# A change to a kernel

A Trainium2 kernel in raw Bass. Each change is traced through the code before it is run; then its result is given, and at the end why.

## The inputs

From the reference program:

~~~python
D_MODEL = 1024
BATCH = 1
SEQ = 512
DEPTH = 2
GRID_W = 64
CTX_LEN = 256
N_MIXERS = 4
KIND_POOL = 0
KIND_CONV = 1
KIND_MLA = 2
KIND_DIFF = 3
ATTN_KINDS = (KIND_MLA, KIND_DIFF)
Q_BLOCK = 128
ROPE_BASE = 10000.0
NORM_EPS = 1e-6
D_FF = 4 * D_MODEL
POOL_WINDOWS = (2, 4, 8, 16)
POOL_GROUP = D_MODEL // len(POOL_WINDOWS)
CONV_WIDTH = 3
MLA_HEADS = D_MODEL // 128
MLA_NOPE = 128
MLA_ROPE = 64
MLA_V = 128
MLA_Q_LORA = 3 * D_MODEL // 8
MLA_KV_LORA = D_MODEL // 4
MLA_SCALE = (MLA_NOPE + MLA_ROPE) ** -0.5
DIFF_HEADS = D_MODEL // 128
DIFF_HEAD_DIM = D_MODEL // (2 * DIFF_HEADS)
DIFF_SCALE = DIFF_HEAD_DIM ** -0.5
kernel_name = "hybrid_interleaved_diffusion_trunk"
_drawn_inputs = setup_inputs
def setup_inputs(seed: int = 0) -> dict:
    key = jax.random.key(seed)
    k = jax.random.split(key, 24)
    def nrm(i, shape, scale):
        return jax.random.normal(k[i], shape, jnp.float32) * scale
    n_pool = len(range(KIND_POOL, DEPTH, N_MIXERS))
    n_conv = len(range(KIND_CONV, DEPTH, N_MIXERS))
    n_mla = len(range(KIND_MLA, DEPTH, N_MIXERS))
    n_diff = len(range(KIND_DIFF, DEPTH, N_MIXERS))
    D = D_MODEL
    return dict(
        x=nrm(0, (BATCH, SEQ, D), 1.0),
        c=nrm(1, (BATCH, D), 1.0),
        ctx=nrm(2, (BATCH, CTX_LEN, D), 1.0),
        c_ctx=nrm(3, (D,), 1.0),
        ada_w=nrm(4, (DEPTH, D, 6 * D), 0.5 * D ** -0.5),
        ada_b=nrm(5, (DEPTH, 6 * D), 0.02),
        norm_g=1.0 + nrm(6, (DEPTH, 4, D), 0.05),
        ffn_w1=nrm(7, (DEPTH, D, D_FF), D ** -0.5),
        ffn_w2=nrm(8, (DEPTH, D_FF, D), D_FF ** -0.5),
        pool_w=nrm(9, (n_pool, len(POOL_WINDOWS), POOL_GROUP, POOL_GROUP), POOL_GROUP ** -0.5),
        pool_scale=1.0 + nrm(10, (n_pool, D), 0.1),
        conv_in_w=nrm(11, (n_conv, D, 3 * D), D ** -0.5),
        conv_w=nrm(12, (n_conv, CONV_WIDTH, D), CONV_WIDTH ** -0.5),
        conv_out_w=nrm(13, (n_conv, D, D), D ** -0.5),
        mla_w_down=nrm(14, (n_mla, D, MLA_Q_LORA + MLA_KV_LORA + MLA_ROPE), D ** -0.5),
        mla_g_q=1.0 + nrm(15, (n_mla, MLA_Q_LORA), 0.05),
        mla_g_kv=1.0 + nrm(16, (n_mla, MLA_KV_LORA), 0.05),
        mla_w_uq=nrm(17, (n_mla, MLA_Q_LORA, MLA_HEADS * (MLA_NOPE + MLA_ROPE)), MLA_Q_LORA ** -0.5),
        mla_w_ukv=nrm(18, (n_mla, MLA_KV_LORA, MLA_HEADS * (MLA_NOPE + MLA_V)), MLA_KV_LORA ** -0.5),
        mla_w_o=nrm(19, (n_mla, MLA_HEADS * MLA_V, D), (MLA_HEADS * MLA_V) ** -0.5),
        diff_w_qkv=nrm(20, (n_diff, D, 3 * D), D ** -0.5),
        diff_lambda=nrm(21, (n_diff, 4, DIFF_HEAD_DIM), 0.1),
        diff_g_subln=1.0 + nrm(22, (n_diff, 2 * DIFF_HEAD_DIM), 0.05),
        diff_w_o=nrm(23, (n_diff, D, D), D ** -0.5),
    )
def setup_inputs(seed=0):
    import zlib
    import numpy as np
    out = dict(_drawn_inputs(seed))
    spreads = {}
    factors = {}
    for name, (base, spread) in spreads.items():
        noise = np.random.default_rng([zlib.crc32(name.encode()), seed]).standard_normal(out[name].shape)
        drawn = base * np.exp(spread * noise) if base else spread * noise
        out[name] = __import__('jax').numpy.asarray(drawn.astype(out[name].dtype))
    for name, factor in factors.items():
        out[name] = (out[name] * factor).astype(out[name].dtype)
    return out
~~~

## The kernel

This version passes the check below. Parts that the changes do not touch are left out, as marked.

~~~python
from contextlib import ExitStack
import concourse.bass as bass
from concourse import mybir
F32 = mybir.dt.float32
F32R = mybir.dt.float32r
ALU = mybir.AluOpType
ACT = mybir.ActivationFunctionType
P = 128
D = 1024
NC = D // P
T = 512
NT = T // P
H = D // 2
Q = D // 4
FF = 4096
EPS = 1e-6
WINDOWS = (2, 4, 8, 16)
GROUPS = len(WINDOWS)
BAND_GROUP = 2
BAND_CHUNK = 2 * BAND_GROUP
BAND = P + WINDOWS[-1]
PAD = WINDOWS[BAND_GROUP - 1] // 2
UK, UN = 4, 512
QUARTERS = 4
QF = FF // QUARTERS
Q_UNITS = 8
POOL_U = 0
FFN_U = (1, 1 + 4 * Q_UNITS + 16)
CONV_U = 1 + 4 * Q_UNITS
OUT_U = CONV_U + 12
UNITS = FFN_U[1] + 4 * Q_UNITS
RAW_SLOTS, W_SLOTS = 2, 3
CV_GROUPS = (0, 1, 3, 4)
CV_COLS = (0, 256, 128, 384)
FIRST_UNITS = (FFN_U[0], CONV_U, FFN_U[1])
FFN_P = (0, 24)
CONV_P, OUT_P = 16, 22
LAST_PAIRS = {1: (FFN_P[0] + 14, FFN_P[0] + 15), 2: (OUT_P, OUT_P + 1), 3: (FFN_P[1] + 14, FFN_P[1] + 15)}
SHIFT_M, SCALE_M, GATE_M, SHIFT_F, SCALE_F, GATE_F = range(6)
PRE = ([(s, c) for c in range(4) for s in (SCALE_M, SHIFT_M)] + [(GATE_M, c) for c in range(4)]
       + [(s, c) for c in range(4) for s in (SCALE_F, SHIFT_F)])
PRE_GATE, PRE_F = 8, 12
SUMS = [(2 * c, 2 * c + 1) for c in range(4)] + [(PRE_GATE + c,) for c in range(4)] + [(PRE_F + 2 * c, PRE_F + 2 * c + 1) for c in range(4)]
PRE_SLOTS = (4, 5, 0, 1, 2, 3, 6, 0, 1, 2, 3, 6, 7, 8, 1, 2, 3, 7, 8, 2)
LATER_SEGS = ((0, GATE_F), (1, SCALE_M), (1, SHIFT_M), (1, GATE_M), (1, SCALE_F), (1, SHIFT_F), (1, GATE_F))
ADA_SLOTS = 3
LATER_AT = [4 + i for i in range(24)] + [28, 28, 29, 29, 30, 30, 35, 35] + [36 + i // 2 for i in range(16)] + [52 + i for i in range(8)]
ROW_AT_UNIT = [LATER_AT[NC * s + NC - 1] + 1 for s in range(len(LATER_SEGS))]
ROW_AT = {LATER_AT[NC * s + NC - 1] + 1: s for s in range(len(LATER_SEGS))}
V_SHIFT, V_SCALE, V_FSHIFT, V_FSCALE, V_G, V_FG, V_CONV, V_END = 0, 8, 16, 24, 32, 40, 48, 72
ADA_BANK = 2
TURN_AT = (6, 10)
BANKS = ((0, 1, 4, 5), (2, 3, 6, 7))
def banks(p):
    first = 0 if p < CONV_P or p >= FFN_P[1] else 1
    return BANKS[first if p % 2 == 0 else 1 - first]
def trunk(nc, x, c, ada_w, ada_b, norm_g, ffn_w1, ffn_w2, pool_w, pool_scale, conv_in_w, conv_w, conv_out_w, out):
    with ExitStack() as ctx:
        def sb(name, shape, dt=F32, stack=ctx):
            return stack.enter_context(nc.sbuf_tensor(name, shape, dt))
        def sem(name):
            return ctx.enter_context(nc.semaphore(name))
        xs = sb("xs", [P, NT, D])
        y = sb("y", [P, NT * D])
        in_hi = sb("in_hi", [P, NC, T], F32R)
        in_lo = sb("in_lo", [P, NC, T], F32R)
# ... lines 67 to 81 left out
        w_hi, w_lo = w_parts[:, :, 0, :], w_parts[:, :, 1, :]
# ... lines 83 to 102 left out
        ps = ctx.enter_context(nc.psum_tensor("ps", [P, 8, T], F32))
        rows_dram = nc.dram_tensor("rows_dram", (len(LATER_SEGS), D), F32, kind="Internal").ap()
# ... lines 105 to 112 left out
        ada_rows_sb, silu_wide = cu, cu[:, :, Q:2 * Q].rearrange("p s (k m) -> p s k m", k=NC)
        junk = work
        SH, TMP, SH_F, TMP_F, A, A_F, A_BY_W = (mod[:, i, :] for i in range(7))
        c_in, vec_in, row_in, out_done = sem("c_in"), sem("vec_in"), sem("row_in"), sem("out_done")
        x_in = [sem(f"x_in{j}") for j in range(NT)]
        raw_in = [sem(f"raw_in{s}") for s in range(RAW_SLOTS)]
        pre_in = [sem(f"pre_in{s}") for s in range(9)]
        ada_in = [sem(f"ada_in{s}") for s in range(ADA_SLOTS)]
        bias_in = [sem(f"bias_in{s}") for s in range(2)]
        g_in = sem("g_in")
        ones_ready, ident_zero, ident_ready, eps_ready, picks_step = sem("ones_ready"), sem("ident_zero"), sem("ident_ready"), sem("eps_ready"), sem("picks_step")
        zero_ready, wide_zero, gate_g_zero, gate_g_in = sem("zero_ready"), sem("wide_zero"), sem("gate_g_zero"), sem("gate_g_in")
        gate_bias = sem("gate_bias")
        pads_ready, row_spread, row_wide = sem("pads_ready"), sem("row_spread"), sem("row_wide")
        bands_one, bands_step, ends_copied, ends_ready = sem("bands_one"), sem("bands_step"), sem("ends_copied"), sem("ends_ready")
        vec_turned, vec_ready = sem("vec_turned"), sem("vec_ready")
        exp_ready, silu_step, silu_ready = sem("exp_ready"), sem("silu_step"), sem("silu_ready")
        x0_sq, x0_rms, x0_rcp, xn_ready = sem("x0_sq"), sem("x0_rms"), sem("x0_rcp"), sem("xn_ready")
        xn_turned, xn_copied = sem("xn_turned"), sem("xn_copied")
        two_step, four_step, windowed = sem("two_step"), sem("four_step"), sem("windowed")
        ada_done, ada_row, ada_turned, cols_read, mod_step = sem("ada_done"), sem("ada_row"), sem("ada_turned"), sem("cols_read"), sem("mod_step")
        scale_ready = sem("scale_ready")
        pool_h, pool_diff, d_hi, d_lo = sem("pool_h"), sem("pool_diff"), sem("d_hi"), sem("d_lo")
        pool_done, gate_sums = sem("pool_done"), sem("gate_sums")
        y0_sq, y0_copied, y0_gated, y0_sum, y0_rms, y0_rcp = sem("y0_sq"), sem("y0_copied"), sem("y0_gated"), sem("y0_sum"), sem("y0_rms"), sem("y0_rcp")
        x1_new, x1_sq, x1_rms, x1_rcp, x1_norm = sem("x1_new"), sem("x1_sq"), sem("x1_rms"), sem("x1_rcp"), sem("x1_norm")
        x1_turned, xt_copied, f_made, f_hi, f_lo = sem("x1_turned"), sem("xt_copied"), sem("f_made"), sem("f_hi"), sem("f_lo")
        ada_used, sum_zero, row_summed, row_made, row_out = sem("ada_used"), sem("sum_zero"), sem("row_summed"), sem("row_made"), sem("row_out")
        gate_in, a_in, sh_in = sem("gate_in"), sem("a_in"), sem("sh_in")
        w_hi_ready, w_lo_ready, unit_done, bank_done = sem("w_hi_ready"), sem("w_lo_ready"), sem("unit_done"), sem("bank_done")
        relu_done, hid_hi, hid_sq, hid_lo = sem("relu_done"), sem("hid_hi"), sem("hid_sq"), sem("hid_lo")
        y_sum, y_sq, y_eps, y_rms, y_rcp = sem("y_sum"), sem("y_sq"), sem("y_eps"), sem("y_rms"), sem("y_rcp")
        v_ready, x_new, x_sq, x_rms, x_rcp = sem("v_ready"), sem("x_new"), sem("x_sq"), sem("x_rms"), sem("x_rcp")
        h_scaled, h_full, h_turned, h_hi, h_lo = sem("h_scaled"), sem("h_full"), sem("h_turned"), sem("h_hi"), sem("h_lo")
        c_copied, cu_ready, cu_pad = sem("c_copied"), sem("cu_ready"), sem("cu_pad")
        z_mid, z_left, z_ready = sem("z_mid"), sem("z_left"), sem("z_ready")
        gated, g_hi, g_lo = sem("gated"), sem("g_hi"), sem("g_lo")
        block = ctx.enter_context(nc.Block())
        def raw_value(u):
            n = 0
            for v in range(u % RAW_SLOTS, u + 1, RAW_SLOTS):
                n += 32 if CONV_U <= v < OUT_U and (v - CONV_U) // 2 in CV_GROUPS else 16
            return n
        def raw_cols(u, cols=slice(0, UN)):
            return raw[:, u % RAW_SLOTS, :].rearrange("p (k n) -> p k n", k=UK)[:, :, cols]
        def w_rows(w):
            return w.rearrange("(k p) n -> p k n", p=P)
        def ada_rows(layer):
            return ada_w[layer].rearrange("(p k) n -> p k n", k=NC)
        def pre_slot(i):
            slot = (raw[:, 1, :], ada_raw[:, 0:2, :].rearrange("p a d -> p (a d)"),
                    ada_sum[:, :, :].rearrange("p a d -> p (a d)"), mod_rows[:, :, :].rearrange("p a d -> p (a d)"),
                    y[:, 0:2 * D], y[:, 2 * D:4 * D], raw[:, 0, :],
                    win[:, 0:4, :].rearrange("p a t -> p (a t)"), win[:, 4:8, :].rearrange("p a t -> p (a t)"))[PRE_SLOTS[i]]
            return slot.rearrange("p (k n) -> p k n", k=NC)
        def pre_value(i):
            return 16 * PRE_SLOTS[:i + 1].count(PRE_SLOTS[i])
        def sums_of(i):
            return next(n for n, pair in enumerate(SUMS) if i in pair)
        def sums_bank(n):
            return ADA_BANK + n % 2
        def is_gate(n):
            return 4 <= n < 8
        def cols_value(n):
            return n + 1 if n < 4 else 4 if n < 8 else n - 3
        def quarter(n):
            return slice(n * Q, (n + 1) * Q)
        def pool_banks(g):
            return ps[:, 0:2, :].rearrange("p a (t n) -> p (a t) n", n=Q)
        def window_bank(n):
            return (6, 7, 4, 5)[n - BAND_CHUNK]
        def bank(p, m):
            return ps[:, banks(p)[m], :]
        def done_value(p, m):
            for first, second in LAST_PAIRS.values():
                if p == first:
                    return 4 * first + 2 * m + 1
                if p == second:
                    return 4 * first + 2 * m + 2
            return 4 * p + m + 1
        def wait_unit(eng, u):
            if u == POOL_U:
                eng.wait_ge(pool_done, GROUPS)
            elif u == 2:
                eng.wait_ge(unit_done, 2)
            elif u == 3:
                eng.wait_ge(bank_done, done_value(0, 3))
            elif (u - 1) % 2 == 0:
                eng.wait_ge(unit_done, (u - 1) // 2 + 1)
            else:
                eng.wait_ge(bank_done, done_value((u - 1) // 2, 3))
        def hid(layer, q, n):
            return (layer * QUARTERS + q) * NC + n
        def y_value(layer, q, h, t):
            first = (layer * QUARTERS + q) * 2 * NT
            return first + (2 * t + h if q == QUARTERS - 1 else h * NT + t) + 1
        def half(h):
            return slice(h * H, (h + 1) * H)
        def toks(t, n=1):
            return slice(t * P, (t + n) * P)
        def tile_value(b, t):
            return (b - 1) * NT + t + 1
        def half_value(b, h, t):
            return (b - 1) * 2 * NT + 2 * t + h + 1
        def turn_bank(b, t):
            return banks(LAST_PAIRS[b][0])[(0, 0, 2, 0)[t]]
        def y_half(b, t, h):
            if b == 2:
                return bank(LAST_PAIRS[2][h], t)
            return y_tok[:, t, half(h)]
        def stat(b, t, k):
            return st[:, b, t, k:k + 1]
        def wait_pos(eng, s, value):
            if value > 0:
                eng.wait_ge(s, value)
        FIRST_TURNED = ((0, 0), (0, 2), (1, 0), (0, 3), (1, 2), (0, 1), (1, 3), (1, 1))
        FIRST_COPIED = ((0, 2), (0, 3), (1, 2), (1, 3))
        FIRST_MADE = ((0, 0), (1, 0), (0, 1), (1, 1), 2, 3)
        FIRST_BANK = {(0, 0): 6, (1, 0): 6, (0, 1): 6, (0, 2): 7, (0, 3): 7, (1, 2): 7, (1, 3): 7, (1, 1): 7}
        def first_part(side, pair):
            return (slice(None), slice(2 * pair, 2 * pair + 2), toks(2 * side, 2))
        def first_turn(side, pair):
            return ps[:, FIRST_BANK[side, pair], :].rearrange("p (n t) -> p n t", n=2)
        def edges(w):
            return [(t, t + w // 2) for t in range(w // 2)], [(t, T - t + w // 2) for t in range(T - w // 2 + 1, T)]
        @block.sync
        def _(sp):
# ... lines 240 to 245 left out
            def load_pre(i):
                before = [b for b in range(i) if PRE_SLOTS[b] == PRE_SLOTS[i]]
                if before:
                    sp.wait_ge(ada_done, before[-1] + 1)
                elif PRE_SLOTS[i] == 6:
                    sp.wait_ge(w_lo_ready, 1)
                elif PRE_SLOTS[i] > 6:
                    sp.wait_ge(d_lo, NC)
                seg, part = PRE[i]
                sp.dma_start(pre_slot(i), ada_rows(0)[:, :, seg * D + part * Q:seg * D + (part + 1) * Q]).then_inc(pre_in[PRE_SLOTS[i]], 16)
            def load_ada(i):
                if i < ADA_SLOTS:
                    sp.wait_ge(ada_done, len(PRE))
                else:
                    sp.wait_ge(ada_used, i - ADA_SLOTS + 1)
                layer, seg = LATER_SEGS[i // NC]
                sp.dma_start(ada_raw[:, i % ADA_SLOTS, :], ada_rows(layer)[:, i % NC, seg * D:(seg + 1) * D]).then_inc(ada_in[i % ADA_SLOTS], 16)
            def load(u):
# ... lines 264 to 271 left out
                elif CONV_U <= u < OUT_U:
                    g, kk = (u - CONV_U) // 2, (u - CONV_U) % 2
                    rows = conv_in_w[0, kk * UK * P:(kk + 1) * UK * P, :]
                    if g in CV_GROUPS:
                        n = CV_GROUPS.index(g) * UN // 2
                        for i in (0, 1):
                            sp.dma_start(raw_cols(u, slice(i * UN // 2, (i + 1) * UN // 2)),
                                         w_rows(rows[:, (1 + i) * D + n:(1 + i) * D + n + UN // 2])).then_inc(done, 16)
                    else:
                        n = (g // 3) * UN
                        sp.dma_start(raw_cols(u), w_rows(rows[:, n:n + UN])).then_inc(done, 16)
                elif OUT_U <= u < FFN_U[1]:
                    g, kk = (u - OUT_U) // 2, (u - OUT_U) % 2
                    sp.dma_start(raw_cols(u), w_rows(conv_out_w[0, kk * UK * P:(kk + 1) * UK * P, g * UN:(g + 1) * UN])).then_inc(done, 16)
                else:
                    layer = 0 if u < CONV_U else 1
# ... lines 288 to 322 left out
        def _(pe):
            def three(o, hi, lo, b_hi, b_lo, start, stop):
                nc.tensor.matmul(o, hi, b_hi, start=start, stop=False)
                nc.tensor.matmul(o, hi, b_lo, start=False, stop=False)
                return nc.tensor.matmul(o, lo, b_hi, start=False, stop=stop)
            def need_weights(u):
                pe.wait_ge(w_lo_ready, u + 1)
            def feat_products(u, k, m, p, chunk, cols, tokens, start, stop):
                n = k * UN + cols[m]
                s = u % W_SLOTS
                return three(bank(p, m)[:, tokens], w_hi[:, s, n:n + P], w_lo[:, s, n:n + P],
                             in_hi[:, chunk, tokens], in_lo[:, chunk, tokens], start, stop)
            def tok_products(u, k, t, p, chunk, start, stop):
                s = u % W_SLOTS
                return three(bank(p, t), mid_hi[:, chunk, toks(t)], mid_lo[:, chunk, toks(t)],
                             w_hi[:, s, k * UN:(k + 1) * UN], w_lo[:, s, k * UN:(k + 1) * UN], start, stop)
            COLS = tuple(m * P for m in range(4))
            ALL = slice(0, T)
            def sum_row(u, p, free):
                s = ROW_AT[u]
                pe.wait_ge(ada_used, NC * (s + 1))
                free(3)
                for j in range(4):
                    mm = nc.tensor.matmul(bank(p + 1, 3)[32 * j:32 * (j + 1), 0:Q], ones[:, 0:32], ada_sum[:, s % 2, quarter(j)],
                                          start=True, stop=True)
                mm.then_inc(row_summed, 1)
            def row_taken(u, m):
                if m == 3 and u - 1 in ROW_AT:
                    pe.wait_ge(row_made, ROW_AT[u - 1] + 1)
            def feat_pair(u, p, free, cols=COLS, next_free=None):
                need_weights(u)
                for k in range(UK):
                    for m in range(4):
                        if k == 0:
                            free(m)
                            row_taken(u, m)
                        last = feat_products(u, k, m, p, k, cols, ALL, k == 0, False)
                last.then_inc(unit_done, 1)
                need_weights(u + 1)
                if u + 1 in ROW_AT:
                    sum_row(u + 1, p, next_free)
                for m in range(4):
                    for k in range(UK):
                        last = feat_products(u + 1, k, m, p, UK + k, cols, ALL, False, k == UK - 1)
                    last.then_inc(bank_done, 1)
            def first_pair(b, u, p, cols=COLS):
                for side in (0, 1):
                    tokens = toks(2 * side, 2)
                    pe.wait_ge(h_lo, tile_value(b, 2 * side + 1))
                    for kk in (0, 1):
                        need_weights(u + kk)
                        if kk == 0 or side == 0:
                            for k in range(UK):
                                for m in range(4):
                                    if (k, kk, side) == (0, 0, 0):
                                        first_free(b, m)
                                    if kk == 1 and 4 * k + m == TURN_AT[0]:
                                        turn_tokens(b, 2)
                                    if kk == 1 and 4 * k + m == TURN_AT[1]:
                                        turn_tokens(b, 3)
                                    last = feat_products(u + kk, k, m, p, kk * UK + k, cols, tokens,
                                                         kk == 0 and k == 0, kk == 1 and k == UK - 1)
                            if side == 1:
                                last.then_inc(unit_done, 1)
                        else:
                            for m in range(4):
                                for k in range(UK):
                                    last = feat_products(u + 1, k, m, p, UK + k, cols, tokens, False, k == UK - 1)
                                last.then_inc(bank_done, 1)
            def tok_pair(u, p, free, need):
                need_weights(u)
                for k in range(UK):
                    need(k)
                    for t in range(NT):
                        if k == 0:
                            free(t)
                            row_taken(u, t)
                        last = tok_products(u, k, t, p, k, k == 0, False)
                last.then_inc(unit_done, 1)
                need_weights(u + 1)
                need(2 * UK - 1)
                for t in range(NT):
                    for k in range(UK):
                        last = tok_products(u + 1, k, t, p, UK + k, False, k == UK - 1)
                    last.then_inc(bank_done, 1)
            def turn_tokens(b, t):
                pe.wait_ge(h_full, tile_value(b, t))
                if t in (1, 3):
                    pe.wait_ge(h_lo, tile_value(b, 0 if t == 1 else 1))
                elif b == 2:
                    pe.wait_ge(v_ready, half_value(b, 0, t + 1))
                else:
                    pe.wait_ge(y_sum, y_value(b // 2, QUARTERS - 1, 0, t + 1))
                at = turn_bank(b, t)
                for n in range(NC):
                    tr = nc.tensor.transpose(ps[:, at + n // 4, (n % 4) * P:(n % 4 + 1) * P], y_tok[:, t, n * P:(n + 1) * P], ident[:, :])
                tr.then_inc(h_turned, 1)
            def first_free(b, m):
                if b == 1:
                    pe.wait_ge(y_sum, y_value(0, QUARTERS - 1, 1, m))
                else:
                    pe.wait_ge(v_ready, half_value(b, 1, m))
            def last_pairs(b, u, free, need):
                p0, p1 = LAST_PAIRS[b]
                need_weights(u)
                for k in range(UK):
                    need(k)
                    for t in range(NT):
# ... lines 431 to 433 left out
                        last = tok_products(u, k, t, p0, k, k == 0, False)
                last.then_inc(unit_done, 1)
                need_weights(u + 1)
                need(2 * UK - 1)
                for t in range(NT):
                    for k in range(UK):
                        last = tok_products(u + 1, k, t, p0, UK + k, False, k == UK - 1)
                    last.then_inc(bank_done, 1)
                    if b < 3 and t == 2:
                        turn_tokens(b, 0)
                    need_weights(u + 2)
                    free(1, t)
                    for k in range(UK):
                        last = tok_products(u + 2, k, t, p1, k, k == 0, False)
                    if t == NT - 1:
                        last.then_inc(unit_done, 1)
                    need_weights(u + 3)
                    for k in range(UK):
                        if b < 3 and (t, k) == (NT - 1, 0):
                            turn_tokens(b, 1)
                        last = tok_products(u + 3, k, t, p1, UK + k, False, k == UK - 1)
                    last.then_inc(bank_done, 1)
            def ffn(layer):
                u0, p0, b = FFN_U[layer], FFN_P[layer], 2 * layer
                for q in range(QUARTERS):
                    u, p = u0 + q * Q_UNITS, p0 + q * 4
                    def summed(h):
                        return lambda t: q and pe.wait_ge(y_sum, y_value(layer, q - 1, h, t))
                    def taken(k):
                        return lambda t: pe.wait_ge(relu_done, hid(layer, q, 4 * k + t) + 1)
                    def need(k):
                        pe.wait_ge(hid_lo, hid(layer, q, k) + 1)
                    if layer == 0 and q == 0:
                        start_pairs()
                    elif q == 0:
                        first_pair(b, u, p)
                        feat_pair(u + 2, p + 1, lambda m: None)
                    else:
                        feat_pair(u, p, summed(0))
                        feat_pair(u + 2, p + 1, summed(1), next_free=taken(0))
                    if q < QUARTERS - 1:
                        tok_pair(u + 4, p + 2, taken(0), need)
                        tok_pair(u + 6, p + 3, taken(1), need)
                    else:
                        last_pairs(b + 1, u + 4, lambda h, t: taken(h)(t), need)
            def add_up(i):
                pe.wait_ge(pre_in[PRE_SLOTS[i]], pre_value(i))
                n = sums_of(i)
                first, last = i == SUMS[n][0], i == SUMS[n][-1]
                if n >= 2 and first:
                    if is_gate(n - 2):
                        pe.wait_ge(gate_sums, n - 2 - 4 + 1)
                    else:
                        pe.wait_ge(cols_read, cols_value(n - 2))
                for k in range(NC):
                    j = k % 4
                    mm = nc.tensor.matmul(ps[32 * j:32 * (j + 1), sums_bank(n), 0:Q], silu_wide[:, i - SUMS[n][0], k, :], pre_slot(i)[:, k, :],
                                          start=first and k < 4, stop=last and k >= 4)
                mm.then_inc(ada_done, 1)
            def stay_busy(at, times):
                for i in range(times):
                    nc.tensor.matmul(ps[:, at, 0:P], ones[:, :], ident[:, :], start=True, stop=True)
            def turn_up(n):
                row = ada_rows_sb[:, n % 2, 0:Q]
                if is_gate(n):
                    part = n - 4
                    pe.wait_ge(gate_sums, part + 1)
                    if part >= 2:
                        pe.wait_ge(y0_gated, part - 1)
# ... lines 503 to 508 left out
            def spread(row):
                for e in range(2):
                    mm = nc.tensor.matmul(ps[:, e, :], ones[0:1, :], row[0:1, half(e)], start=True, stop=True)
                mm.then_inc(row_spread, 1)
            def turn_x(j):
                pe.wait_ge(xn_ready, j + 1)
                if j >= 2:
                    pe.wait_ge(xn_copied, j - 1)
                at = 4 + 2 * (j % 2)
                for n in range(NC):
                    tr = nc.tensor.transpose(ps[:, at + n // 4, (n % 4) * P:(n % 4 + 1) * P], xn[:, j, n * P:(n + 1) * P], ident[:, :])
                tr.then_inc(xn_turned, 1)
# ... lines 521 to 534 left out
            def pool_group(g):
                pe.wait_ge(d_lo, 2 * g + 2)
                wait_pos(pe, y0_copied, g)
                for t in range(NT):
                    for kk in range(2):
                        n = 2 * g + kk
                        mm = three(pool_banks(g)[:, t, :], in_hi[:, n, toks(t)], in_lo[:, n, toks(t)],
                                   w_hi[:, 0, n * Q:(n + 1) * Q], w_lo[:, 0, n * Q:(n + 1) * Q], kk == 0, kk == 1)
                mm.then_inc(pool_done, 1)
            def turn_first(side, pair):
                pe.wait_ge(x1_norm, 2 * side + 2)
                pe.wait_ge(y0_gated, GROUPS)
                if FIRST_BANK[side, pair] == 6:
# ... lines 548 to 551 left out
                else:
                    wait_pos(pe, xt_copied, FIRST_COPIED.index((side, pair)))
                o = first_turn(side, pair)
                for n in range(2):
# ... lines 556 to 558 left out
            def start_pairs():
                def part(side, pair):
                    pe.wait_ge(f_lo, FIRST_MADE.index((side, pair)) + 1)
                    need_weights(1)
                    for k in (2 * pair, 2 * pair + 1):
                        for m in range(4):
                            last = feat_products(1, k, m, 0, k, COLS, toks(2 * side, 2), k == 0 and side == 0, False)
                    return last
                def third_unit(pair):
                    pe.wait_ge(f_lo, FIRST_MADE.index(pair) + 1)
                    for k in (2 * pair - UK, 2 * pair - UK + 1):
                        for m in range(4):
                            last = feat_products(3, k, m, 0, UK + k, COLS, ALL, False, k == UK - 1)
                            if k == UK - 1:
                                last.then_inc(bank_done, 1)
                def second_unit(m):
                    need_weights(2)
                    for k in range(UK):
                        last = feat_products(2, k, m, 1, k, COLS, ALL, k == 0, False)
                    return last
# ... lines 579 to 594 left out
                add_up(PRE_F + 6)
                part(1, 1).then_inc(unit_done, 1)
                pe.wait_ge(f_made, 4)
                second_unit(2)
# ... lines 599 to 605 left out
                third_unit(3)
                second_unit(1).then_inc(unit_done, 1)
                need_weights(4)
                for m in range(4):
                    for k in range(UK):
                        last = feat_products(4, k, m, 1, UK + k, COLS, ALL, False, k == UK - 1)
                    last.then_inc(bank_done, 1)
            pe.wait_ge(ident_ready, 1)
            pe.wait_ge(vec_in, 16 * 5)
            nc.tensor.transpose(ps[:, ADA_BANK, 0:V_END], vec_rows, ident[0:V_END, 0:V_END]).then_inc(vec_turned, 1)
            pe.wait_ge(ones_ready, 1)
            pe.wait_ge(row_in, 16 * 2)
# ... lines 618 to 663 left out
            def conv_free(g, m):
                before = g - 2
                if before < 0:
                    return
                if before in CV_GROUPS:
                    pe.wait_ge(cu_ready, 2 * CV_GROUPS.index(before) + m // 2 + 1)
                else:
                    pe.wait_ge(gated, 4 * (before // 3) + m + 1)
# ... lines 672 to 680 left out
        def _(act):
            def split_hi(u):
                act.wait_ge(raw_in[u % RAW_SLOTS], raw_value(u))
                if u >= W_SLOTS:
                    wait_unit(act, u - W_SLOTS)
                nc.scalar.activation(w_hi[:, u % W_SLOTS, :], raw[:, u % RAW_SLOTS, :], ACT.Copy).then_inc(w_hi_ready, 1)
            def hidden(layer, q, k):
                p = FFN_P[layer] + q * 4 + k
                for m in range(4):
                    n = 4 * k + m
                    i = hid(layer, q, n)
                    act.wait_ge(bank_done, done_value(p, m))
                    wait_pos(act, hid_lo, i - 1)
                    nc.scalar.activation(work[:, n % 2, :], bank(p, m), ACT.Relu).then_inc(relu_done, 1)
                    act.wait_ge(relu_done, i + 1)
                    nc.scalar.activation(mid_hi[:, n, :], work[:, n % 2, :], ACT.Square).then_inc(hid_hi, 1)
            def y_squares(b, h, t):
                v = half_value(b, h, t)
                if b == 2:
                    act.wait_ge(bank_done, done_value(LAST_PAIRS[b][h], t))
                else:
                    act.wait_ge(y_sum, y_value(b // 2, QUARTERS - 1, h, t))
                wait_pos(act, y_sq, v - 1)
                wait_pos(act, x_sq, min((b - 1) * NT + t, 2 * NT))
                nc.scalar.activation(junk[:, 0, :], y_half(b, t, h), ACT.Square, accum_out=stat(b, t, h)).then_inc(y_sq, 1)
            def y_first(b, t):
                y_squares(b, 0, t)
                act.wait_ge(y_sq, half_value(b, 0, t))
                nc.scalar.activation(stat(b, t, 2), stat(b, t, 0), ACT.Identity, bias=eps[:, 0:1], scale=1.0 / D).then_inc(y_eps, 1)
            def y_second(b, t):
                y_squares(b, 1, t)
                act.wait_ge(y_sq, half_value(b, 1, t))
                act.wait_ge(y_eps, tile_value(b, t))
                nc.scalar.activation(stat(b, t, 3), stat(b, t, 1), ACT.Sqrt, bias=stat(b, t, 2), scale=1.0 / D).then_inc(y_rms, 1)
            def y_root(b, t):
                y_first(b, t)
                y_second(b, t)
            def x_root(b, t):
                act.wait_ge(x_new, tile_value(b, t))
                wait_pos(act, x_sq, tile_value(b, t) - 1)
                act.wait_ge(y_sq, half_value(b, 1, t))
                nc.scalar.activation(junk[:, :, :], xs[:, t, :].rearrange("p (a n) -> p a n", a=2), ACT.Square, accum_out=stat(b, t, 5)).then_inc(x_sq, 1)
                act.wait_ge(x_sq, tile_value(b, t))
                nc.scalar.activation(stat(b, t, 6), stat(b, t, 5), ACT.Sqrt, bias=eps[:, 0:1], scale=1.0 / D).then_inc(x_rms, 1)
            def tokens_hi(b, t):
                act.wait_ge(h_turned, tile_value(b, t))
                at = turn_bank(b, t)
                nc.scalar.activation(in_hi[:, :, toks(t)], ps[:, at:at + 2, :].rearrange("p a (n q) -> p (a n) q", q=P), ACT.Copy).then_inc(h_hi, 1)
            def boundary(b):
                u = FIRST_UNITS[b]
# ... lines 731 to 750 left out
            def ffn(layer):
                u0 = FFN_U[layer]
                for q in range(QUARTERS):
                    for j in range(Q_UNITS):
                        u = u0 + q * Q_UNITS + j
                        if q == QUARTERS - 1 and j >= 6:
                            break
                        if u > u0:
                            split_hi(u + 2)
                        if j in (1, 3):
                            hidden(layer, q, j // 2)
# ... lines 762 to 772 left out
            def first_squares(j):
                act.wait_ge(x_in[j], 16)
                nc.scalar.activation(win[:, 2 * j:2 * j + 2, :], xs[:, j, :].rearrange("p (a n) -> p a n", a=2), ACT.Square, accum_out=st0[:, 0, j:j + 1]).then_inc(x0_sq, 1)
                act.wait_ge(x0_sq, j + 1)
                nc.scalar.activation(st0[:, 1, j:j + 1], st0[:, 0, j:j + 1], ACT.Sqrt, bias=eps[:, 0:1], scale=1.0 / D).then_inc(x0_rms, 1)
            def copy_x(j):
                act.wait_ge(xn_turned, j + 1)
                at = 4 + 2 * (j % 2)
                nc.scalar.activation(xn_in[:, :, toks(j)], ps[:, at:at + 2, :].rearrange("p a (n q) -> p (a n) q", q=P), ACT.Copy).then_inc(xn_copied, 1)
            def copy_sums(n):
                act.wait_ge(ada_done, SUMS[n][-1] + 1)
                if n >= 2:
                    act.wait_ge(ada_turned, n - 1)
                nc.scalar.activation(ada_rows_sb[:, n % 2, 0:Q], ps[:, sums_bank(n), 0:Q], ACT.Copy).then_inc(ada_row, 1)
# ... lines 787 to 796 left out
            def pool_input(n):
                g = n // 2
                act.wait_ge(mod_step, g + 1)
                act.wait_ge(cols_read, g + 1)
                if g == 0:
                    act.wait_ge(two_step, 1)
                elif g < BAND_GROUP:
                    act.wait_ge(four_step, 1)
                else:
                    act.wait_ge(xn_copied, NT)
                nc.scalar.activation(xn_in[:, n, :], xn_in[:, n, :], ACT.Identity, bias=SH[:, n:n + 1], scale=A[:, n:n + 1]).then_inc(pool_h, 1)
            def diff_hi(n):
                act.wait_ge(pool_diff, n + 1)
                nc.scalar.activation(in_hi[:, n, :], win[:, n, :], ACT.Identity, bias=SH[:, n:n + 1]).then_inc(d_hi, 1)
            def group_squares(g):
                act.wait_ge(y0_copied, g + 1)
                wait_pos(act, y0_sq, NT * g)
                for t in range(NT):
                    nc.scalar.activation(junk[:, t // 2, (t % 2) * Q:(t % 2 + 1) * Q], y_tok[:, t, quarter(g)], ACT.Square,
                                         accum_out=st_y[:, t, g:g + 1]).then_inc(y0_sq, 1)
            def first_root(t):
                act.wait_ge(x1_new, t + 1)
                act.wait_ge(y0_sq, NT * GROUPS)
                wait_pos(act, x1_sq, t)
                nc.scalar.activation(junk[:, :, :], xs[:, t, :].rearrange("p (a n) -> p a n", a=2), ACT.Square, accum_out=st0[:, 5, t:t + 1]).then_inc(x1_sq, 1)
                act.wait_ge(x1_sq, t + 1)
                nc.scalar.activation(st0[:, 6, t:t + 1], st0[:, 5, t:t + 1], ACT.Sqrt, bias=eps[:, 0:1], scale=1.0 / D).then_inc(x1_rms, 1)
            def copy_first(side, pair):
                act.wait_ge(x1_turned, FIRST_TURNED.index((side, pair)) + 1)
                nc.scalar.activation(xt[first_part(side, pair)], first_turn(side, pair), ACT.Copy).then_inc(xt_copied, 1)
            def first_hi(i):
                act.wait_ge(f_made, i + 1)
                part = first_part(*FIRST_MADE[i]) if i < 4 else (slice(None), slice(2 * FIRST_MADE[i], 2 * FIRST_MADE[i] + 2))
                nc.scalar.activation(in_hi[part], xt[part], ACT.Copy).then_inc(f_hi, 1)
            copy_sums(0)
            split_hi(POOL_U)
# ... lines 833 to 880 left out
            for g in range(6):
# ... lines 882 to 885 left out
                if g in CV_GROUPS:
                    for s in (0, 1):
                        n = 2 * CV_GROUPS.index(g) + s
                        act.wait_ge(bank_done, done_value(CONV_P + g, 2 * s))
                        wait_pos(act, cu_ready, n - 1)
                        nc.scalar.activation(work[:, s, :], bank(CONV_P + g, 2 * s), ACT.Copy).then_inc(c_copied, 1)
                        act.wait_ge(cu_ready, n + 1)
                        nc.scalar.activation(y_feat[:, n, :], cu[:, s, 1:T + 1], ACT.Copy, scale=vec[:, V_CONV + NC + n:V_CONV + NC + n + 1]).then_inc(z_mid, 1)
# ... lines 894 to 905 left out
        def _(dve):
            def split_lo(u):
                dve.wait_ge(w_hi_ready, u + 1)
                nc.vector.tensor_tensor(w_lo[:, u % W_SLOTS, :], raw[:, u % RAW_SLOTS, :], w_hi[:, u % W_SLOTS, :].bitcast(F32), ALU.subtract).then_inc(w_lo_ready, 1)
            def add_ada(i):
                s, k = i // NC, i % NC
                dve.wait_ge(ada_in[i % ADA_SLOTS], 16 * (i // ADA_SLOTS + 1))
                if k == 0:
                    dve.wait_ge(bias_in[s % 2], 16 * (s // 2 + 1))
                wait_pos(dve, ada_used, i)
                nc.vector.scalar_tensor_tensor(out=ada_sum[:, s % 2, :], in0=ada_raw[:, i % ADA_SLOTS, :], scalar=silu_t[:, 3, k:k + 1],
                                               in1=ada_sum[:, s % 2, :], op0=ALU.mult, op1=ALU.add).then_inc(ada_used, 1)
            def hidden(layer, q, k):
                for m in range(4):
                    n = 4 * k + m
                    i = hid(layer, q, n)
                    dve.wait_ge(hid_hi, i + 1)
                    nc.vector.tensor_tensor(work[:, n % 2, :], work[:, n % 2, :], work[:, n % 2, :], ALU.mult).then_inc(hid_sq, 1)
                    dve.wait_ge(hid_sq, i + 1)
                    nc.vector.tensor_tensor(mid_lo[:, n, :], work[:, n % 2, :], mid_hi[:, n, :].bitcast(F32), ALU.subtract).then_inc(hid_lo, 1)
            def add_y(layer, q, h, t):
                p = FFN_P[layer] + q * 4 + 2 + h
                dve.wait_ge(bank_done, done_value(p, t))
                if q == 0:
                    nc.vector.tensor_copy(y_tok[:, t, half(h)], bank(p, t)).then_inc(y_sum, 1)
                else:
                    dve.wait_ge(y_sum, y_value(layer, q - 1, h, t))
                    nc.vector.tensor_tensor(y_tok[:, t, half(h)], y_tok[:, t, half(h)], bank(p, t), ALU.add).then_inc(y_sum, 1)
            def make_v(b, h, t):
                dve.wait_ge(y_sq, half_value(b, h, t))
                dve.wait_ge(gate_in, 16 * b)
                nc.vector.tensor_tensor(y_tok[:, t, half(h)], y_half(b, t, h), gate_row[:, half(h)], ALU.mult).then_inc(v_ready, 1)
            def free_banks(b, t):
                for h in range(2):
                    if b == 2:
                        make_v(b, h, t)
                    else:
                        add_y(b // 2, QUARTERS - 1, h, t)
            def weigh(b, t):
                if b != 2:
                    for h in range(2):
                        make_v(b, h, t)
            def finish_y(b, t):
                free_banks(b, t)
                weigh(b, t)
            def y_recip(b, t):
                dve.wait_ge(y_rms, tile_value(b, t))
                nc.vector.reciprocal(stat(b, t, 4), stat(b, t, 3)).then_inc(y_rcp, 1)
                dve.wait_ge(y_rcp, tile_value(b, t))
                dve.wait_ge(v_ready, half_value(b, 1, t))
            def new_x(b, t):
                y_recip(b, t)
                nc.vector.scalar_tensor_tensor(out=xs[:, t, :], in0=y_tok[:, t, :], scalar=stat(b, t, 4), in1=xs[:, t, :],
                                               op0=ALU.mult, op1=ALU.add).then_inc(x_new, 1)
            def scale_h(b, t):
                dve.wait_ge(x_rms, tile_value(b, t))
                nc.vector.reciprocal(stat(b, t, 7), stat(b, t, 6)).then_inc(x_rcp, 1)
                dve.wait_ge(x_rcp, tile_value(b, t))
                dve.wait_ge(a_in, 16 * b)
                nc.vector.scalar_tensor_tensor(out=y_tok[:, t, :], in0=xs[:, t, :], scalar=stat(b, t, 7), in1=a_row,
                                               op0=ALU.mult, op1=ALU.mult).then_inc(h_scaled, 1)
            def shift_h(b, t):
                dve.wait_ge(h_scaled, tile_value(b, t))
                dve.wait_ge(sh_in, 16 * b)
                nc.vector.tensor_tensor(y_tok[:, t, :], y_tok[:, t, :], sh_row, ALU.add).then_inc(h_full, 1)
            def tokens_lo(b, t):
                dve.wait_ge(h_hi, tile_value(b, t))
                at = turn_bank(b, t)
                nc.vector.tensor_tensor(in_lo[:, :, toks(t)], ps[:, at:at + 2, :].rearrange("p a (n q) -> p (a n) q", q=P),
                                        in_hi[:, :, toks(t)].bitcast(F32), ALU.subtract).then_inc(h_lo, 1)
            def boundary(b):
                u = FIRST_UNITS[b]
# ... lines 978 to 1025 left out
            def step(u):
                if u not in FIRST_UNITS:
                    split_lo(u + 2)
                for i, at in enumerate(LATER_AT):
                    if at == u:
                        add_ada(i)
                if u in ROW_AT:
                    finish_row(ROW_AT[u])
            def ffn(layer):
                for q in range(QUARTERS):
                    for j in range(Q_UNITS):
                        if q == QUARTERS - 1 and j >= 6:
                            break
                        step(FFN_U[layer] + q * Q_UNITS + j)
                        if j in (1, 3):
                            hidden(layer, q, j // 2)
                        if j in (5, 7) and q < QUARTERS - 1:
                            for t in range(NT):
                                add_y(layer, q, j // 2 - 2, t)
# ... lines 1045 to 1054 left out
            def norm_x(j):
                dve.wait_ge(x0_rms, j + 1)
                nc.vector.reciprocal(st0[:, 8, j:j + 1], st0[:, 1, j:j + 1]).then_inc(x0_rcp, 1)
                dve.wait_ge(x0_rcp, j + 1)
                nc.vector.tensor_scalar(xn[:, j, :], xs[:, j, :], st0[:, 8, j:j + 1], None, ALU.mult).then_inc(xn_ready, 1)
            def row_on_all(i, row):
                dve.wait_ge(row_spread, i + 1)
                nc.vector.tensor_copy(row.rearrange("p (a n) -> p a n", a=2), ps[:, 0:2, :]).then_inc(row_wide, 1)
# ... lines 1063 to 1085 left out
            def two_tokens():
                dve.wait_ge(pads_ready, 1)
                dve.wait_ge(xn_copied, NT)
                nc.vector.tensor_tensor(win[:, 0:2, :], xn_fm[:, 0:2, PAD - 1:PAD - 1 + T], xn_fm[:, 0:2, PAD:PAD + T], ALU.add).then_inc(two_step, 1)
                dve.wait_ge(two_step, 1)
                nc.vector.tensor_scalar(win[:, 0:2, 0:1], win[:, 0:2, 0:1], 2.0, None, ALU.mult).then_inc(two_step, 1)
            def four_tokens():
                nc.vector.tensor_tensor(pairs[:, :, 0:T + 2], xn_fm[:, 2:4, PAD - 2:PAD + T], xn_fm[:, 2:4, PAD - 1:PAD + T + 1], ALU.add).then_inc(four_step, 1)
                dve.wait_ge(four_step, 1)
                nc.vector.tensor_tensor(win[:, 2:4, :], pairs[:, :, 0:T], pairs[:, :, 2:T + 2], ALU.add).then_inc(four_step, 1)
                dve.wait_ge(four_step, 2)
                for tokens in edges(4):
                    for t, count in tokens:
                        op = nc.vector.tensor_scalar(win[:, 2:4, t:t + 1], win[:, 2:4, t:t + 1], 4 / count, None, ALU.mult)
                op.then_inc(four_step, 1)
# ... lines 1101 to 1129 left out
            def diff_lo(n):
                dve.wait_ge(d_hi, n + 1)
                nc.vector.scalar_tensor_tensor(out=in_lo[:, n, :], in0=win[:, n, :], scalar=SH[:, n:n + 1], in1=in_hi[:, n, :].bitcast(F32),
                                               op0=ALU.add, op1=ALU.subtract).then_inc(d_lo, 1)
            def gate_copy(part):
                n = 4 + part
                dve.wait_ge(ada_done, SUMS[n][0] + 1)
                dve.wait_ge(ada_turned, n - 1)
                dve.wait_ge(gate_g_in, 16 * 2)
                dve.wait_ge(gate_bias, 1)
                nc.vector.scalar_tensor_tensor(out=ada_rows_sb[:, n % 2, 0:Q], in0=ps[:, sums_bank(n), 0:Q], scalar=ident[:, 0:1],
                                               in1=g_row[:, quarter(part)], op0=ALU.add, op1=ALU.mult).then_inc(gate_sums, 1)
            def group_out(g):
                dve.wait_ge(pool_done, g + 1)
                nc.vector.tensor_tensor(y_tok[:, :, quarter(g)], pool_banks(g), pool_row[:, quarter(g)].unsqueeze(1).to_broadcast([P, NT, Q]),
                                        ALU.mult).then_inc(y0_copied, 1)
            def group_gate(g):
                dve.wait_ge(ada_turned, 4 + g + 1)
                gate = ps[:, 6 + g % 2, 0:Q].unsqueeze(1).to_broadcast([P, NT, Q])
                dve.wait_ge(y0_sq, NT * (g + 1))
                nc.vector.tensor_tensor(y_tok[:, :, quarter(g)], y_tok[:, :, quarter(g)], gate, ALU.mult).then_inc(y0_gated, 1)
            def first_x(t):
                dve.wait_ge(y0_rcp, 1)
                dve.wait_ge(y0_gated, GROUPS)
                nc.vector.scalar_tensor_tensor(out=xs[:, t, :], in0=y_tok[:, t, :], scalar=st0[:, 4, t:t + 1], in1=xs[:, t, :],
                                               op0=ALU.mult, op1=ALU.add).then_inc(x1_new, 1)
            def first_norm(t):
                dve.wait_ge(x1_rms, t + 1)
                nc.vector.reciprocal(st0[:, 7, t:t + 1], st0[:, 6, t:t + 1]).then_inc(x1_rcp, 1)
                dve.wait_ge(x1_rcp, t + 1)
                nc.vector.tensor_scalar(y_tok[:, t, :], xs[:, t, :], st0[:, 7, t:t + 1], None, ALU.mult).then_inc(x1_norm, 1)
            def first_input(i):
                if i < 4:
                    side, pair = FIRST_MADE[i]
                    dve.wait_ge(x1_turned, FIRST_TURNED.index((side, pair)) + 1)
                    part = toks(2 * side, 2)
                else:
# ... lines 1167 to 1175 left out
            def first_lo(i):
                dve.wait_ge(f_hi, i + 1)
                part = first_part(*FIRST_MADE[i]) if i < 4 else (slice(None), slice(2 * FIRST_MADE[i], 2 * FIRST_MADE[i] + 2))
                nc.vector.tensor_tensor(in_lo[part], xt[part], in_hi[part].bitcast(F32), ALU.subtract).then_inc(f_lo, 1)
            two_tokens()
            four_tokens()
# ... lines 1182 to 1250 left out
            for g in range(6):
                step(CONV_U + 2 * g)
                step(CONV_U + 2 * g + 1)
                if g in CV_GROUPS:
                    for s in (0, 1):
                        n = 2 * CV_GROUPS.index(g) + s
                        dve.wait_ge(bank_done, done_value(CONV_P + g, 2 * s + 1))
                        dve.wait_ge(c_copied, n + 1)
                        wait_pos(dve, z_ready, n - 1)
                        nc.vector.tensor_tensor(cu[:, s, 1:T + 1], work[:, s, :], bank(CONV_P + g, 2 * s + 1), ALU.mult).then_inc(cu_ready, 1)
                        dve.wait_ge(z_mid, n + 1)
                        nc.vector.scalar_tensor_tensor(out=y_feat[:, n, :], in0=cu[:, s, 0:T], scalar=vec[:, V_CONV + n:V_CONV + n + 1],
# ... lines 1263 to 1285 left out
        def _(pool):
# ... lines 1287 to 1313 left out
            def clear_sum(s):
                layer, seg = LATER_SEGS[s]
                nc.gpsimd.memset(ada_sum[:, s % 2, :], 0.0).then_inc(sum_zero, 1)
                zeroed[0] += 1
                pool.wait_ge(sum_zero, zeroed[0])
                pool.dma_start(ada_sum[0:1, s % 2, :], ada_b[layer:layer + 1, seg * D:(seg + 1) * D]).then_inc(bias_in[s % 2], 16)
            def next_g(layer, n):
                for j in range(4):
                    pool.dma_start(g_four[32 * j:32 * (j + 1), :], norm_g[layer, n:n + 1, quarter(j)].to_broadcast([32, Q])).then_inc(g_in, 16)
# ... lines 1323 to 1328 left out
            WEIGHTED = [(layer, {SCALE_M: 0, GATE_M: 1, SCALE_F: 2, GATE_F: 3}[seg]) for layer, seg in LATER_SEGS if seg not in (SHIFT_M, SHIFT_F)]
# ... lines 1330 to 1354 left out
_INS = ['x', 'c', 'ada_w', 'ada_b', 'norm_g', 'ffn_w1', 'ffn_w2', 'pool_w', 'pool_scale', 'conv_in_w', 'conv_w', 'conv_out_w']
def kernel(**inputs):
# ... lines 1357 to 1362 left out
    for name in _INS:
        a = _np.ascontiguousarray(inputs[name])
        arrays[f"in_{name}_dram"] = a
        args.append(nc.dram_tensor(f"in_{name}_dram", a.shape, _mybir.dt.from_np(a.dtype), kind="ExternalInput").ap())
    args.append(nc.dram_tensor("out_dram", (1, T, D), _mybir.dt.float32, kind="ExternalOutput").ap())
# ... lines 1368 to 1371 left out
~~~

## The check

Each version is built for the chip and then run in the instruction-level simulator with its race detector on. The run must end, and the outputs must be finite and agree with the reference within bounds. A version can fail by a data race, a semaphore race, a deadlock, NaN or inf, wrong values, a read of memory that it has not written, or a refusal by the build. The simulator fills memory that was never written with NaN and refuses most reads of bytes that still belong to an earlier tile.

## Change 1, to the kernel above

~~~diff
--- before.py
+++ after.py
@@ -140,6 +140,7 @@
         ada_used, sum_zero, row_summed, row_made, row_out = sem("ada_used"), sem("sum_zero"), sem("row_summed"), sem("row_made"), sem("row_out")
         gate_in, a_in, sh_in = sem("gate_in"), sem("a_in"), sem("sh_in")
         w_hi_ready, w_lo_ready, unit_done, bank_done = sem("w_hi_ready"), sem("w_lo_ready"), sem("unit_done"), sem("bank_done")
+        rows_done = sem("rows_done")
         relu_done, hid_hi, hid_sq, hid_lo = sem("relu_done"), sem("hid_hi"), sem("hid_sq"), sem("hid_lo")
         y_sum, y_sq, y_eps, y_rms, y_rcp = sem("y_sum"), sem("y_sq"), sem("y_eps"), sem("y_rms"), sem("y_rcp")
         v_ready, x_new, x_sq, x_rms, x_rcp = sem("v_ready"), sem("x_new"), sem("x_sq"), sem("x_rms"), sem("x_rcp")
@@ -365,6 +366,37 @@
                     for k in range(UK):
                         last = feat_products(u + 1, k, m, p, UK + k, cols, ALL, False, k == UK - 1)
                     last.then_inc(bank_done, 1)
+            def row_pair(u, p, free):
+                rows = (slice(0, P // 2), slice(P // 2, P))
+                need_weights(u)
+                for turn in (0, 1):
+                    if turn == 1:
+                        pe.wait_ge(rows_done, 1)
+                    for kk in (0, 1):
+                        need_weights(u + kk)
+                        s = (u + kk) % W_SLOTS
+                        parts = [(k, e) for k in range(UK) for e in (0, 1)]
+                        if (turn, kk) == (1, 1):
+                            parts = [(k, e) for e in (0, 1) for k in range(UK)]
+                        for k, e in parts:
+                            for i, (w, x) in enumerate(((w_hi, in_hi), (w_hi, in_lo), (w_lo, in_hi))):
+                                for h in (1 - turn, turn) if turn else (0, 1):
+                                    side = h if turn == 0 else 1 - h
+                                    m = 2 * side + e
+                                    if (turn, kk, k, i) == (0, 0, 0, 0):
+                                        free(m)
+                                    n = k * UN + m * P
+                                    last = nc.tensor.matmul(bank(p, m), w[rows[h], s, n:n + P], x[rows[h], kk * UK + k, :],
+                                                            start=(turn, kk, k, i) == (0, 0, 0, 0), stop=(turn, kk, k, i) == (1, 1, UK - 1, 2))
+                                    if (turn, kk, k, i) == (1, 1, UK - 1, 2):
+                                        if m < 2:
+                                            last.then_inc(bank_done, 1)
+                                        elif m == 3:
+                                            last.then_inc(bank_done, 2)
+                        if turn == 0 and kk == 1:
+                            last.then_inc(rows_done, 1)
+                        if turn == 1 and kk == 0:
+                            last.then_inc(unit_done, 1)
             def first_pair(b, u, p, cols=COLS):
                 for side in (0, 1):
                     tokens = toks(2 * side, 2)
@@ -469,7 +501,10 @@
                         first_pair(b, u, p)
                         feat_pair(u + 2, p + 1, lambda m: None)
                     else:
-                        feat_pair(u, p, summed(0))
+                        if layer == 1 and q == 2:
+                            row_pair(u, p, summed(0))
+                        else:
+                            feat_pair(u, p, summed(0))
                         feat_pair(u + 2, p + 1, summed(1), next_free=taken(0))
                     if q < QUARTERS - 1:
                         tok_pair(u + 4, p + 2, taken(0), need)
~~~

### Trace

1. The hunks in order.
 - Hunk 1 adds the semaphore `rows_done`.
 - Hunk 2 adds `row_pair(u, p, free)` on the tensor queue. It reads `w_hi`, `w_lo`, `in_hi`, `in_lo` in partition halves 0–63 and 64–127, writes the four banks `bank(p, 0..3)`, and increments `bank_done`, `rows_done`, `unit_done`.
 - Hunk 3 calls `row_pair` in place of `feat_pair(u, p, summed(0))` when `layer == 1 and q == 2`.

2. Which trip is affected? `FFN_U[1]` is 1+32+16 = 49, so u = 49+16 = 65 and the second unit is 66. `p` is `FFN_P[1] + 8` = 32. This branch runs once, so `pe.wait_ge(rows_done, 1)` against one increment to 1 counts correctly. `banks(32)` gives `BANKS[0]` = (0, 1, 4, 5): m=0,1,2,3 are physical banks 0, 1, 4, 5.

3. Does losing `row_taken` and `sum_row` matter? `feat_pair` acted on them only where 64 or 66 is in `ROW_AT`. From `LATER_AT`, the keys are 12, 20, 28, 36, 40, 44 and 60. Neither 64 nor 66 is there, so nothing was removed for this pair.

4. Operands. `w_hi[rows[h], s, n:n+P]` is [64, 128], and `x[rows[h], kk * UK + k, :]` is [64, 512]; both start at partition 0 or both at 64. The output is 128 partitions of one full 2 KiB bank. The Trainium skill's tensor engine page puts row-tile positions at 0/32/64/96, set by the operand start, so both halves are legal. The bytes are those that `feat_products` reads, with `need_weights(u + kk)` before each half. The writers of `in_hi` and `in_lo` for layer 1 finished before quarter 0.

5. Turn 0 by hand. `h` runs (0, 1) with `side = h`, so at e=0 half 0 writes m=0 and half 1 writes m=2; at e=1 they write m=1 and m=3. Through all of turn 0, banks 0 and 1 (m=0,1) see only row half 0, and banks 4 and 5 see only half 1. Row tiles sharing a bank is the case the PSUM page warns of; here it does not arise inside the turn. The first trip k=0, i=0 has `start` true once per bank, after `free(m)`, in the order m = 0, 2, 1, 3. `free` waits for `y_value(1, 1, 0, t)` = 41+t, values due from quarter 1's `add_y` with no dependence on this pair.

6. Turn boundary. Half 1 now goes to banks that half 0 wrote. Can the two tiles overlap there? `rows_done` rides the last matmul of turn 0 (k=3, e=1, i=2, h=1). Matmuls complete in program order per the tensor engine page, so the wait covers every turn 0 write. That closes the row-tile collision.

7. The sums. For m=0: turn 0 gives partitions 0–63 over eight chunks and three products; turn 1 with h=1 gives partitions 64–127 over the same. Only the (0, 0, 0, 0) matmuls carry `start`, so no later one clears a bank. `stop` falls at (1, 1, 3, 2), once per bank. The total equals that of `feat_pair`.

8. `unit_done`. It rises after the last matmul of turn 1, kk 0, the last read of unit 65's weights. `wait_unit(act, 65)` asks for 33, and pair 32 is the 33rd. Unit 68 takes slot 2 after that. Unit 66's slot frees at `done_value(32, 3)` = 132, the end of the pair. Both units' weights must be present in turn 0; unit 66 uses slot 0, last held by unit 63, which the previous pair has finished with. Unit 67 needs unit 64. No cycle is visible.

9. `bank_done`, with 128 before the pair. Consumers wait on `done_value(32, m)` = 129, 130, 131, 132 for m=0..3. What order does turn 1 give? The iterable is `(1 - turn, turn) if turn else (0, 1)`; with turn = 1 the tuple is (0, 1). So h=0 comes first, with `side = 1 - h` = 1, then h=1 with side 0. At kk=1, `parts` runs e=0 for k=0..3 and then e=1 for k=0..3.
 - e=0, k=3, i=2: h=0 ends m=2 with no increment; h=1 ends m=0 with +1, giving 129.
 - e=1, k=3, i=2: h=0 ends m=3 with `last.then_inc(bank_done, 2)`, giving 131.
 - Then h=1 ends m=1 with +1, giving 132.

10. Does 130 still mean that m=1 is finished? In `hidden`, m=1 does `act.wait_ge(bank_done, done_value(p, m))` with value 130, then `nc.scalar.activation(work[:, n % 2, :], bank(p, m), ACT.Relu)`. The counter jumps from 129 to 131 at the end of m=3. The wait is then satisfied while the final matmul of m=1 (k=3, i=2, h=1), a write of all of bank 1 of `ps`, is still to come in the tensor queue. Nothing else orders it: `wait_pos(act, hid_lo, i - 1)` concerns `work`, and `relu_done` is ScalarE's own.

11. Could ScalarE be held long enough by other work? Between 129 and 131 lie the e=1 matmuls, 24 at 512 columns each. ScalarE has one Relu and one Square of 512 elements to do meanwhile, plus a `hid_lo` wait that for m=1 covers an earlier chunk only. It is thus likely already parked at the 130 wait when m=3 completes. Even if delayed, the wait value proves only m=3's completion. Since the two halves are different row groups, the final pair may overlap in time and the gap may be short, but that is timing, not order.

12. The other waits. m=0 at 129 is right. m=2 at 131: m=2 ended before m=0, so its data is complete. m=3 at 132 is right. The increment of 2 on a compute instruction sits oddly with the Trainium skill's "compute semaphores by 1"; the skill does not say that a build refuses it, and `bank_done` has only the tensor queue as its incrementer here, so no two sources compete for a wait.

13. Weighing. The sums, start flags, weight slots and turn boundary close. What remains is the reversed order in turn 1: the double increment for m=3 comes before m=1 is complete, so ScalarE's read of bank 1 is unordered with the tensor engine's final write of it. This holds on every schedule as an ordering fact, and the same overlap is a same-bank access by two engines. Wrong values from a missing last product could follow, but the detector should meet the unordered pair first. A refusal over the increment of 2 is a lesser possibility. The forecast is a data race on `bank(32, 1)`.

Verdict before the run: it fails with a data race (chance of passing: 5 in 100).

### Result

The version failed with a data race.

~~~text
PsumBankConflict: PSUM bank conflict (core 0): Activation READ(ps) and the earlier PE WRITE(ps) both use PSUM bank 1, partitions 0-31, and nothing orders them: the earlier instruction is PE instruction #3977 and engine Activation is only synchronized with PE instructions through #3976.
Prior Instruction I-4786 :  PE Matmult out=[dt.float32@ps_set+512:[[4096, 128], [1, 512]]] in=[dt.float32r@in_hi_set+265728:[[4096, 64], [1, 512]], dt.float32r@w_parts_set+790144:[[12288, 64], [1, 128]]] start_tensor_calc=False stop_tensor_calc=True tile_size=(64, 128) tile_position=(64, 0)  update:S[bank_done]++1
Current Instruction I-6363 : ACT Activation wait:S[hid_lo]>=48 out=[dt.float32@work_set+512:[[1024, 128], [1, 512]]] in=[dt.float32@ps_set+512:[[4096, 128], [1, 512]], 0, 1, 0] func=ActivationFunctionType.Relu  update:S[relu_done]++1
~~~

## Trying a fix

Step 10 found this fault. PE #3977 is the closing matmul of m=1, whose `tile_position=(64, 0)` means h=1; #3976, by the trace's order m=3's closing matmul, supplies the increment that admits the Relu on bank 1. m=1 must close before m=3.

~~~diff
--- before.py
+++ after.py
@@ -381,5 +381,5 @@
                         for k, e in parts:
                             for i, (w, x) in enumerate(((w_hi, in_hi), (w_hi, in_lo), (w_lo, in_hi))):
-                                for h in (1 - turn, turn) if turn else (0, 1):
+                                for h in (turn, 1 - turn):
                                     side = h if turn == 0 else 1 - h
                                     m = 2 * side + e
~~~

Turn 0 keeps h = 0, 1; turn 1 runs h = 1, 0. The banks now close as m=0 (129), m=2, m=1 (130), m=3 (132). Each wait from 129 to 132 then follows its bank's last write; m=2's 131 is met by the step to 132. Each half keeps its banks within a turn, and `unit_done` still follows the last use of unit 65. The main risk is a later fault that this one hid. Chance of passing: 93 in 100.

The patched version passed the check.

The run confirms the count of `bank_done` with m=1 ahead of m=3; it was simulated, not run on a chip. The patch cures the fault and gives up nothing: halves, turns and the increment of 2 stay. "m=1 must close before m=3" is too strong: with the old order, no increment on m=3 and 3 on m=1 would, by the code, also suffice. The run did not test that.

## Why change 1 failed

The rule comes from the code: a counter value must imply completion of the bank that it names. `feat_pair` kept it by finishing the banks in the order m = 0 to 3, with one `bank_done` increment after each bank's last product. A run on a chip could go wrong (not run): the PSUM page says that two engines on one bank and quadrant at the same time collide and that the reader mostly gets wrong data. By the code, the read may also miss the last product.

The trace in hindsight. The forecast was right. Steps 9 and 10 decided it. Step 4 is false in "finished before quarter 0": `first_pair` calls `turn_tokens(b, 2)` and `turn_tokens(b, 3)`, so the second half of `in_hi` and `in_lo` is made inside quarter 0; its side 1 waits for `h_lo` at `tile_value(2, 3)` = 8, still before this pair. Step 11 is false in "Between 129 and 131 lie the e=1 matmuls, 24": the increment to 131 is on the 23rd, and the 24th is m=1's last. The patched version keeps the increment of 2, so step 12's doubt about a build refusal is settled for this check.

To carry over. When a change reorders matmuls that share one completion counter, list the order in which the increments fire and test that each waited value is reached only after its own bank's last write, above all where one increment counts for two.
